# A change to a kernel

A Trainium2 kernel in raw Bass. Each change is traced through the code before it is run; then its result is given, and at the end why.

## The inputs

From the reference program:

~~~python
D_MODEL = 1024
BATCH = 1
SEQ = 256
DEPTH = 2
DEC_BATCH = 8
DEC_SEQ = 8
PAST_LEN = 2048
PAGE_SIZE = 128
POOL_GROUPS = 4
POOL_GROUP_DIM = 128
POOL_WIDTH = POOL_GROUPS * POOL_GROUP_DIM
POOL_WINDOWS = (2, 4, 8, 16)
POOL_BUF = max(POOL_WINDOWS) - 1
POOL_OUT_GROUP = D_MODEL // POOL_GROUPS
CONV_WIDTH = 512
CONV_KERNEL = 31
CONV_BUF = CONV_KERNEL - 1
DN_HEADS = 4
DN_DK = 128
DN_DV = 128
DN_QK = DN_HEADS * DN_DK
DN_V = DN_HEADS * DN_DV
QKV_WIDTH = 2 * DN_QK + DN_V
SHORT_KERNEL = 4
SHORT_BUF = SHORT_KERNEL - 1
CHUNK = 64
N_BRANCH = 3
POOL_OFF = 0
CONV_A_OFF = POOL_OFF + POOL_WIDTH
CONV_B_OFF = CONV_A_OFF + CONV_WIDTH
QKV_OFF = CONV_B_OFF + CONV_WIDTH
Z_OFF = QKV_OFF + QKV_WIDTH
DNA_OFF = Z_OFF + DN_V
DNB_OFF = DNA_OFF + DN_HEADS
GATE_OFF = DNB_OFF + DN_HEADS
IN_COLS = GATE_OFF + N_BRANCH * D_MODEL
D_FF = 2816
N_EXPERTS = 8
TOP_K = 2
D_FF_EXPERT = 1408
N_DENSE = (DEPTH + 1) // 2
N_MOE = DEPTH // 2
DEEPNORM_ALPHA = (2 * DEPTH) ** 0.25
~~~

The reference program's inputs, by name, type and shape:

~~~text
x_prompt: float32 [1, 256, 1024]
x_sample: float32 [8, 8, 1024]
state_pool: float32 [2, 8, 15, 512]
state_conv: float32 [2, 8, 30, 512]
state_qkv_conv: float32 [2, 8, 3, 1536]
state_delta: float32 [2, 8, 4, 128, 128]
w_in: float32 [2, 1024, 6664]
w_pool: float32 [2, 4, 128, 256]
pool_scale: float32 [2, 1024]
w_dw: float32 [2, 31, 512]
b_dw: float32 [2, 512]
conv_ln_g: float32 [2, 512]
conv_ln_b: float32 [2, 512]
w_conv_out: float32 [2, 512, 1024]
w_short: float32 [2, 4, 1536]
a_log: float32 [2, 4]
dt_bias: float32 [2, 4]
dn_norm_g: float32 [2, 128]
w_dn_out: float32 [2, 512, 1024]
w_out: float32 [2, 1024, 1024]
ln1_g: float32 [2, 1024]
ln1_b: float32 [2, 1024]
ffn_wg: float32 [1, 1024, 2816]
ffn_wu: float32 [1, 1024, 2816]
ffn_wd: float32 [1, 2816, 1024]
w_router: float32 [1, 1024, 8]
b_router: float32 [1, 8]
moe_wg: float32 [1, 8, 1024, 1408]
moe_wu: float32 [1, 8, 1024, 1408]
moe_wd: float32 [1, 8, 1408, 1024]
ln2_g: float32 [2, 1024]
ln2_b: float32 [2, 1024]
~~~

## The kernel

This version passes the check below. Parts that the changes do not touch are left out, as marked.

~~~python
import numpy as np
DEPTH, D, SEQ, NSEQ, TS = 2, 1024, 256, 8, 8
T = SEQ + NSEQ * TS
KT = D // 128
H = 4
CK, SK_, PB = 31, 4, 15
CB, SB = CK - 1, SK_ - 1
FT = 11
NE = 8
CAP = 128
ALPHA = (2 * DEPTH) ** 0.25
CHUNK = 64
# ... lines 13 to 17 left out
N_QKV, N_AB, N_POOL, N_Z, N_G, N_YP, N_YC, N_YD, N_WO = 12, 8, 4, 4, 24, 1, 4, 4, 8
# ... lines 19 to 23 left out
U_YC = U_YP + N_YP
U_YD = U_YC + N_YC
U_WO = U_YD + N_YD
# ... lines 27 to 43 left out
NPAR = _at
# ... lines 45 to 53 left out
def build(nc, io):
# ... lines 55 to 60 left out
    with ctx:
# ... lines 62 to 87 left out
        (cxp, cxs, pxp, pxs, E1) = lay(EXT, ("cxp", [128, H, CB + SEQ], f32), ("cxs", [128, H, NSEQ, CB + TS], f32),
                                       ("pxp", [128, H, PB + SEQ], f32), ("pxs", [128, H, NSEQ, PB + TS], f32))
        (Ss, E2) = lay(EXT, ("Ss", [128, H, NSEQ, 128], f32))
        (qxp, qxs, qh, qT, kT, vT, Z, S, oT, tp, ts, TEMP) = lay(
            max(E1, E2), ("qxp", [128, 2, SB + SEQ], f32), ("qxs", [128, 2, NSEQ, SB + TS], f32),
            ("qh", [128, 12, NSEQ, SB], f32),
            ("qT", [128, H, T], f32), ("kT", [128, H, T], f32), ("vT", [128, H, T], f32), ("Z", [128, H, T], f32),
            ("S", [128, H, 128], f32), ("oT", [128, H, T], f32),
            ("tp", [128, 12, SB], f32), ("ts", [128, 12, NSEQ, SB], f32))
        (NT, YY, vb, kb, eg, aT, decT, dif, cacc, XX, T1, NN, kd, yb, E3) = lay(
            TEMP, *[(n, [128, H, 128], f32) for n in ("NT", "YY", "vb", "kb", "eg", "aT", "decT")],
            ("dif", [128, H, T], f32),
            ("cacc", [128, H, T], f32), *[(n, [128, H, 128], f32) for n in ("XX", "T1", "NN", "kd")],
            ("yb", [128, 2, T], f32))
        gb, dec, uu, wT, vn, tt = XX, YY, XX, T1, NN, yb
        (vblk, _) = lay(E3 - size([1, 2, T]) - 4 * size([1, H, 128]), ("vblk", [64, NSEQ, 128], f32))
# ... lines 104 to 107 left out
        (Hh, Hl, acc, gbc, sg, hf, E6) = lay(HT, ("Hh", [128, FT, T], f32r), ("Hl", [128, FT, T], f32r),
                                             ("acc", [128, KT, T], f32), ("gbc", [128, NE, T], f32),
                                             ("sg", [128, 2, T], f32), ("hf", [128, 2, T], f32))
# ... lines 111 to 123 left out
        def sem(name):
            return ctx.enter_context(nc.semaphore(name))
        def C(name, rows=128):
            o, w = CON[name]
            return con[0:rows, o:o + w]
        def ones(rows=128, n=128):
            return C("ones", rows).broadcast_to([rows, n])
        def picked(i):
            o, _ = CON["pick"]
            return con[:, o + 7 - i:o + 15 - i]
        def spread(i):
            return C("ident", 8)[:, i:i + 1].broadcast_to([8, 128])
        def P(l, name, i=0):
            o, _ = PAR[name]
            return par[:, l, o + i:o + i + 1]
        def over(ap, n):
# ... lines 140 to 146 stand in the diff
        hist_zero, vch, ach = sem("hist_zero"), sem("vch"), sem("ach")
        qc_done, qt_done, qs_done, sqr_done = sem("qc_done"), sem("qt_done"), sem("qs_done"), sem("sqr_done")
        ssq_done, nrm_root, nrm_inv = sem("ssq_done"), sem("nrm_root"), sem("nrm_inv")
        tails_done = sem("tails_done")
# ... lines 151 to 157 stand in the diff
        yp_done, mix_done = sem("yp_done"), sem("mix_done")
        dmm, d_act, d_dve = sem("dmm"), sem("d_act"), sem("d_dve")
        gb_made, dif_made, kdec_made, eg_made = sem("gb_made"), sem("dif_made"), sem("kdec_made"), sem("eg_made")
        arg_made, dec_made, xy0_made = sem("arg_made"), sem("dec_made"), sem("xy0_made")
        s_zero, rms_sq, rms_sum, rms_inv, o_made = sem("s_zero"), sem("rms_sq"), sem("rms_sum"), sem("rms_inv"), sem("o_made")
        vblk_made = sem("vblk_made")
        fraw_in = [sem(f"fraw_in{i}") for i in range(5)]
        f_hi, f_lo, f_done = sem("f_hi"), sem("f_lo"), sem("f_done")
        f_silu, f_uev, f_dev, f_h = sem("f_silu"), sem("f_uev"), sem("f_dev"), sem("f_h")
        f_hhi, f_hlo, acc_init = sem("f_hhi"), sem("f_hlo"), sem("acc_init")
# ... lines 168 to 218 left out
        def number(l, t, name):
            return l * len(PROD) + [(a, b) for a, b, _ in PROD].index((t, name))
# ... lines 221 to 223 left out
        def read(l, t, name):
            return consumed(number(l, t, name))
        def dbank(j):
            return PS[4 + j % 4]
        SPL, NSPL = {"d": 0, "c": 4, "o": 8, "m": 12, "x1": 20, "x2": 28}, 36
        def split(l, name, i):
            return 8 + l * NSPL + SPL[name] + i + 1
        def x_split(l):
            return 8 if l == 0 else split(l - 1, "x2", 7)
# ... lines 233 to 238 stand in the diff
            return (conv_dve, l * PTAP + i + 1) if i < PTAP else (tap_added, tap_at(l, i, CK - 1))
        def tap_at(l, i, k):
            return (l * (4 - PTAP) + i - PTAP) * CK + k + 1
# ... lines 242 to 274 left out
        STEPS = []
        def whole(u):
            return [("part", (u, p)) for p in range(4)] + [("unit", u)]
        for u in range(N_QKV):
            STEPS += whole(u) + [("qconv", u)]
            STEPS += [("qact", u - 1)] if u else []
            STEPS += [("ssq", u - 2)] if 2 <= u < 10 else []
            STEPS += [("ab", 0)] if u == 3 else []
            STEPS += [("root", 0)] if u == 10 else []
# ... lines 284 to 292 stand in the diff
        STEPS += [("qact", 11)] + fill[:8]
        fill = fill[8:]
# ... lines 295 to 302 left out
        def ready(s):
            if s[0] == "pool":
                return ("unit", U_POOL + s[1][0]) in STEPS
            return s[1][1] > 0 or ("glu", s[1][0]) in STEPS
        CHAIN = [(t, n) for t, n, _ in PROD if n != "rs" and not (t == 2 and n[0] in "bs")]
        total, done = sum(weight(n) for _, n in CHAIN), 0.0
        early = sum(weight(n) for t, n in CHAIN if t < 2)
# ... lines 310 to 317 stand in the diff
                    STEPS += [todo.pop(0)]
        assert not fill and not taps and not ptaps
        STEPS += [("delta", (2, "rs"))] + whole(U_YD - 2)
        for i in range(H):
# ... lines 322 to 337 stand in the diff
                    m, c = divmod(n - 3, NB)
                    sp.wait_ge(w_lo, m * NU + min(2 * c + 2, NU))
                w = min(2, NU - 2 * b)
                sp.dma_start(raw[:, n % 3, 0:w, :], io["w_mix"][l, :, 2 * b:2 * b + w, :]).then_inc(raw_in[n % 3], 16)
            def load_experts(l):
                lo, hi = e_range(l)
                with sp.Fori(lo, hi) as e:
                    for i in range(FU):
                        sp.wait_ge(f_lo, e * FU + (i + 1))
                        k = KT if i < 2 * FT else FT
                        if l == 0:
                            o = i * UNIT if i < 2 * FT else 2 * FT * UNIT + (i - 2 * FT) * FUNIT
                            src = io["w_ffn"][bass.ds(e, 1), :, o:o + k * 128].rearrange("e p n -> p (e n)")
                            dst = fraw[:, i % 5, 0:k * 128]
                        else:
                            w = io["w_moe"][bass.ds(e - lo, 1)].rearrange("e p n -> p (e n)")
                            if i < 2 * FT:
                                o, n, c = (i % 2) * MG * FUNIT, FUNIT, i // 2
                            else:
                                o, n, c = (MG + MU) * FUNIT, D, i - 2 * FT
# ... lines 358 to 370 stand in the diff
                    if b == (U_G + 20) // 2:
                        sp.wait_ge(glu_done, 4 * (l + 1))
                        sp.wait_ge(*evicted(l, U_Z))
                        sp.wait_ge(tails_done, 12 * (l + 1))
                        for dst, src in ((io["o_conv_p"][l], cxp[:, :, SEQ:]), (io["o_conv_s"][l], cxs[:, :, :, :]),
                                         (io["o_pool_p"][l], pxp[:, :, SEQ:]), (io["o_pool_s"][l], pxs[:, :, :, :]),
                                         (io["o_qkv_p"][l], tp[:, :, :]), (io["o_qkv_s"][l], ts[:, :, :, :])):
                            sp.dma_start(dst, src).then_inc(out_done, 16)
                    if b == (U_YP + 2) // 2:
                        sp.wait_ge(d_made, 8 * (l + 1))
                        sp.wait_ge(*conved(l, PTAP - 1))
# ... lines 382 to 390 left out
                sp.wait_ge(split_lo, split(l, "m", 7))
                if l == 0:
                    load_experts(l)
                else:
                    with sp.Fori(0, NE) as e:
                        for i in range(MN):
                            sp.wait_ge(*m_rest_before(e, i))
                            o = min(i, MG + MU) * FUNIT + max(i - MG - MU, 0) * D
                            sp.dma_start(mraw[:, i % MRAW, 0:mwidth(i)],
                                         io["w_moe"][bass.ds(e, 1), :, o:o + mwidth(i)].rearrange("e p n -> p (e n)"))\
                                .then_inc(m_raw[i % MRAW], 16)
# ... lines 402 to 408 stand in the diff
        def _(pool):
            def expert_rests(l):
                with pool.Fori(*e_range(l)) as e:
                    for i in range(FU):
                        w = UNIT if i < 2 * FT else FUNIT
                        pool.wait_ge(f_hi, e * FU + (i + 1))
                        pool.tensor_tensor(fl[:, i % 3, 0:w], fraw[:, i % 5, 0:w],
                                           fh[:, i % 3, 0:w].bitcast(f32), ALU.subtract).then_inc(f_lo, 1)
            def rest(n):
                if n >= DEPTH * NU:
                    return
                l, u = divmod(n, NU)
                b = l * NB + u // 2
                pool.wait_ge(w_hi, n + 1)
                pool.tensor_tensor(Wl[:, n % 3, :], raw[:, b % 3, u % 2, :],
                                   Wh[:, n % 3, :].bitcast(f32), ALU.subtract).then_inc(w_lo, 1)
# ... lines 425 to 460 left out
        def _(act):
            steps = [0]
            def link(ins):
                steps[0] += 1
                ins.then_inc(ach, 1)
                act.wait_ge(ach, steps[0])
            def head(n):
                if n >= DEPTH * NU:
                    return
                l, u = divmod(n, NU)
                b = l * NB + u // 2
                act.wait_ge(raw_in[b % 3], (b // 3 + 1) * 16)
                if n >= 3:
                    act.wait_ge(unit_done, n - 2)
                act.activation(Wh[:, n % 3, :], raw[:, b % 3, u % 2, :], ACT.Copy).then_inc(w_hi, 1)
            def unit(l, u):
# ... lines 477 to 480 left out
                pr, sa = bank[:, 0:SEQ], bank[:, SEQ:T].rearrange("p (b t) -> p b t", b=NSEQ)
                if u < U_AB:
                    if u >= 2:
# ... lines 484 to 490 stand in the diff
                    act.activation(qxp[:, u % 2, SB:], pr, ACT.Copy)
                    act.activation(qxs[:, u % 2, :, SB:], sa, ACT.Copy).then_inc(evict_act, 1)
                elif u < U_POOL:
                    i = (u - U_AB) // 2
                    if (u - U_AB) % 2 == 0:
                        act.activation(cxp[:, i, CB:], pr, ACT.Copy, scale=0.5)
                        act.activation(cxs[:, i, :, CB:], sa, ACT.Copy, scale=0.5).then_inc(evict_act, 1)
                    else:
                        if i:
                            act.wait_ge(glu_done, l * 4 + i)
                        act.activation(std[:, :], bank[:, 0:T], ACT.Tanh, scale=0.5).then_inc(evict_act, 1)
# ... lines 502 to 526 left out
            def tap(l, i, k):
# ... lines 528 to 533 left out
                dst = cacc[:, i, :] if k == 0 else G[:, 20 + n % 4, :]
# ... lines 535 to 537 left out
                ins = act.activation(dst[:, SEQ:T].rearrange("p (b t) -> p b t", b=NSEQ), cxs[:, i, :, k:k + TS], f,
                                     scale=w, **kw)
# ... lines 540 to 545 left out
            def qact(l, i):
                dst = (qT, kT, vT)[i // 4][:, i % 4, :]
# ... lines 548 to 559 left out
            def ab_part(l):
# ... lines 561 to 567 left out
                act.activation(tmp3[:, 1, :, :], tmp3[:, 1, :, :], ACT.Ln, bias=1.0).then_inc(ab_act, 1)
                act.activation(tmp3[:, 2, 0, :], par[:, l, PAR["a_log"][0]:PAR["a_log"][0] + 4], ACT.Exp).then_inc(ab_act, 1)
                act.activation(sc[:, 1, :, :], ab[:, :, 4:8], ACT.Tanh, scale=0.5).then_inc(ab_act, 1)
            def ln(l, w):
                k, n0 = 8, ln_at(l, w)
                src = (None, X, acc)[w]
                for m in range(k):
                    act.wait_ge(ln_cent, n0 + m + 1)
                    if m >= 2:
                        act.wait_ge(ln_sqs, sqs_at(l, w) + m - 1)
                    act.activation(sq[:, m % 2, :], src[:, m, :], ACT.Square).then_inc(ln_sq, 1)
# ... lines 579 to 603 stand in the diff
                    act.wait_ge(d_made, l * 8 + 2 * i + 2)
                    act.activation(Xh[:, 4 + i, :], dif[:, i, :], ACT.Copy).then_inc(split_hi, 1)
            def csplit(l):
                for m in range(4):
                    act.wait_ge(csilu, l * 4 + m + 1)
                    act.activation(Xh[:, m, :], cacc[:, m, :], ACT.Copy, scale=0.5).then_inc(split_hi, 1)
            def delta(l, t, name):
# ... lines 611 to 664 left out
            def mix(l, m):
# ... lines 666 to 705 left out
            def experts():
                for q in range(0, 12, 2):
                    t, half, lo = q // 4, q // 2 % 2, q % 2
# ... lines 709 to 715 left out
                def gathered(e, n):
                    act.wait_ge(m_g, e * 4 + (n + 1))
                    dst = (xeh if n == 0 else xel)[:, 0:4, :]
# ... lines 719 to 725 left out
                with act.Fori(0, NE) as e:
# ... lines 727 to 730 left out
                    for i in range(MN):
# ... lines 732 to 738 left out
                        if i == 7 + SCAT:
                            act.wait_ge(m_pt, e + 1)
                            act.activation(gslot[:, :], PS[6][:, T:T + 1], ACT.Copy)
                            act.activation(PT[:, :], PS[6][:, 0:T], ACT.Copy).then_inc(m_ptc, 1)
                        if i == MG + MU - 1:
                            gathered(e + 1, 0)
                            gathered(e + 1, 2)
                            for c in range(3):
                                k = min(4, FT - 4 * c)
                                act.wait_ge(m_t, e * 3 + (c + 1))
                                act.activation(hTh[:, 4 * c:4 * c + k, :],
# ... lines 750 to 760 stand in the diff
                        part(l, *x)
                    elif kind == "unit":
# ... lines 763 to 767 left out
                    elif kind == "ab":
                        ab_part(l)
# ... lines 770 to 776 stand in the diff
                        csplit(l)
                    elif kind == "ln":
                        ln(l, x)
                    elif kind == "delta":
                        delta(l, *x)
                    elif kind == "rms":
# ... lines 783 to 790 stand in the diff
                    router(l)
# ... lines 792 to 798 stand in the diff
                head((l + 1) * NU)
                head((l + 1) * NU + 1)
        @block.tensor
        def _(pe):
# ... lines 803 to 806 left out
            def part(l, u, p):
                n = l * NU + u
# ... lines 809 to 824 stand in the diff
                    if p == 0:
                        pe.wait_ge(split_lo, split(l, "d", 3))
                    for m in (2 * p, 2 * p + 1):
                        bank_free(pe, l, g + m)
                        c = slice(128 * m, 128 * m + 128)
                        mm3(gbank(l, g + m)[:, 0:T], hi[:, c], lo[:, c], Xh[:, 4 + m // 2, :], Xl[:, 4 + m // 2, :],
# ... lines 831 to 835 left out
                else:
                    k0 = 0 if u < U_YD else 4
                    m = p // 2
                    if p == 0 and u in (U_YC, U_YD):
                        pe.wait_ge(split_lo, split(l, "c" if u < U_YD else "o", 3))
                    if p % 2 == 0:
                        bank_free(pe, l, g + m)
                    for k in (2 * (p % 2), 2 * (p % 2) + 1):
                        c = slice(512 * m + 128 * k, 512 * m + 128 * k + 128)
                        ins = mm3(gbank(l, g + m)[:, 0:T], hi[:, c], lo[:, c], Xh[:, k0 + k, :], Xl[:, k0 + k, :],
                                  k == 0, k == 3)
# ... lines 847 to 852 stand in the diff
                for t in range(3):
                    for k in range(KT):
                        ins = pe.matmul(PS[6][0:rows(t), 8 * t:8 * t + 8], X[:, k, cols(t)], wab[:, k, :],
                                        start=(k == 0), stop=(k == KT - 1))
                ins.then_inc(ab_done, 1)
            def ln(l, w):
                k, n0 = 8, ln_at(l, w)
                src = (None, X, acc)[w]
                if w == 1:
                    pe.wait_ge(*read(l, 2, "s31"))
# ... lines 863 to 873 left out
            def delta(l, t, name):
# ... lines 875 to 916 left out
                elif name in ("kt", "vt"):
# ... lines 918 to 920 left out
                    src = kT if name == "kt" else vT
# ... lines 922 to 996 left out
                else:
                    h, half = int(name[1]), int(name[2])
# ... lines 999 to 1018 left out
            def experts():
                for q in range(12):
                    t, half, lo = q // 4, q // 2 % 2, q % 2
# ... lines 1022 to 1036 left out
                def gather(e, n):
                    src, half = (xth if n < 2 else xtl), n % 2
# ... lines 1039 to 1107 left out
            def ffn(l):
                lo, hi = e_range(l)
                with pe.Fori(lo, hi) as e:
                    for i in range(FU):
# ... lines 1112 to 1119 left out
                            pe.wait_ge(f_dev, e * 8 + (8 + p - 2 * FT + 1))
                        pe.wait_ge(f_lo, e * FU + (5 + i + 1))
                        if i == 2 * FT:
# ... lines 1123 to 1128 stand in the diff
                        ins.then_inc(f_done, 1)
            pe.sem_inc(m_done, MN)
            pe.sem_inc(m_ylo, 1)
            pe.sem_inc(m_acc, 2)
            pe.sem_inc(f_done, 3)
# ... lines 1134 to 1140 stand in the diff
                        part(l, *x)
# ... lines 1142 to 1158 stand in the diff
                        ffn(l)
                ln(l, 2)
        @block.vector
        def _(dve):
# ... lines 1163 to 1167 left out
            def link(ins):
                dve.wait_ge(vch, step(ins))
            def seqs(ap):
                return ap.rearrange("p (b t) -> p b t", b=NSEQ)
            def qconv(l, i):
                dst = (qT, kT, vT)[i // 4][:, i % 4, :]
# ... lines 1174 to 1176 left out
                for k in range(SK_):
                    w = P(l, "w_short", SK_ * i + k)
                    for part in (0, 1):
                        src = qxp[:, s, k:k + SEQ] if part == 0 else qxs[:, s, :, k:k + TS]
# ... lines 1181 to 1191 left out
            def qact(l, i):
                dst = (qT, kT, vT)[i // 4][:, i % 4, :]
# ... lines 1194 to 1222 left out
            def pool(l, i, part):
# ... lines 1224 to 1226 left out
                if True:
                    src = pxp[:, i, :] if part == 0 else pxs[:, i, :, :]
# ... lines 1229 to 1249 left out
            def tap(l, i, k):
                w = P(l, "w_dw", CK * i + k)
                for part in (0, 1):
                    src = cxp[:, i, k:k + SEQ] if part == 0 else cxs[:, i, :, k:k + TS]
# ... lines 1254 to 1265 left out
            def ln(l, w):
                k, n0 = 8, ln_at(l, w)
                src = (None, X, acc)[w]
                dve.wait_ge(ln_sum, 2 * l + w)
                for m in range(k):
                    if w == 1:
                        dve.wait_ge(*evicted(l, FIRST[U_WO + m]))
                    else:
                        dve.wait_ge(acc_ready, l + 1)
                    dve.scalar_tensor_tensor(out=src[:, m, :], in0=PS[6][:, 0:T], scalar=-1.0 / (128 * k), in1=src[:, m, :],
                                             op0=ALU.mult, op1=ALU.add).then_inc(ln_cent, 1)
# ... lines 1277 to 1300 stand in the diff
                    dve.tensor_tensor(Xl[:, 4 + i, :], dif[:, i, :], Xh[:, 4 + i, :].bitcast(f32), ALU.subtract)\
                        .then_inc(split_lo, 1)
            def csplit(l):
                for m in range(4):
                    dve.wait_ge(split_hi, split(l, "c", m))
                    dve.scalar_tensor_tensor(out=Xl[:, m, :], in0=cacc[:, m, :], scalar=0.5,
                                             in1=Xh[:, m, :].bitcast(f32), op0=ALU.mult, op1=ALU.subtract)\
                        .then_inc(split_lo, 1)
            def delta(l, t, name):
# ... lines 1310 to 1322 left out
                if name[0] == "n":
                    i = int(name[1])
                    dst = (qT if i < 4 else kT)[:, i % 4, :]
# ... lines 1326 to 1369 left out
                elif name == "A":
                    link(dve.tensor_tensor(decT[0:r, :, 0:r], decT[0:r, :, 0:r], over(C("cum_" + p, r), H), ALU.mult))
                    dve.wait_ge(*read(l, 0, "n3"))
                    dst = eg[:, :, :] if t < 2 else wT[:, :, 64:128]
# ... lines 1374 to 1404 left out
                elif name == "p":
                    dve.wait_ge(*read(l, t, "u"))
# ... lines 1407 to 1409 left out
                    dve.tensor_tensor(at[0], at[0], both[:, :, :, 0, :], ALU.subtract).then_inc(inc, 1)
                elif name == "o":
                    dve.wait_ge(*read(l, t, "p"))
                    dve.tensor_tensor(oT[:, :, cols(t)], oT[:, :, cols(t)], b4, ALU.add).then_inc(inc, 1)
                elif name == "v":
                    dve.wait_ge(*read(l, t, "v"))
# ... lines 1416 to 1429 stand in the diff
                                         op0=ALU.mult, op1=ALU.mult).then_inc(o_made, 1)
                dve.wait_ge(split_hi, split(l, "o", h))
                dve.tensor_tensor(Xl[:, 4 + h, :], oT[:, h, :], Xh[:, 4 + h, :].bitcast(f32), ALU.subtract)\
                    .then_inc(split_lo, 1)
            def part(l, u, p):
                if u != U_YP:
                    return
                for m in (2 * p, 2 * p + 1):
                    dve.wait_ge(*evicted(l, FIRST[U_YP] + m))
                    dve.scalar_tensor_tensor(out=G[:, m, :], in0=G[:, m, :], scalar=1.0, in1=yb[:, m % 2, :],
                                             op0=ALU.add, op1=ALU.mult).then_inc(yp_done, 1)
# ... lines 1441 to 1455 left out
            def mix(l, m):
# ... lines 1457 to 1470 left out
            def ffn(l):
                lo, hi = e_range(l)
                def rest(e, j):
                    dve.wait_ge(f_hhi, e * FT + (j + 1))
                    dve.tensor_tensor(Hl[:, j, :], hf[:, j % 2, :], Hh[:, j, :].bitcast(f32), ALU.subtract).then_inc(f_hlo, 1)
# ... lines 1476 to 1526 left out
            def experts():
                for q in range(1, 12, 2):
                    t, half = q // 4, q // 2 % 2
# ... lines 1530 to 1557 left out
                def gathered(e, n):
                    dve.wait_ge(m_g, e * 4 + (n + 1))
                    dst = (xeh if n == 1 else xel)[:, 4:8, :]
# ... lines 1561 to 1571 left out
                def add(e, m):
# ... lines 1573 to 1585 left out
                with dve.Fori(0, NE) as e:
# ... lines 1587 to 1590 left out
                    for i in range(MN):
# ... lines 1592 to 1600 left out
                        if i == MG + MU - 1:
# ... lines 1602 to 1609 left out
                            for c in range(3):
                                k = min(4, FT - 4 * c)
                                dve.wait_ge(m_thi, e * 3 + (c + 1))
                                dve.tensor_tensor(hTl[:, 4 * c:4 * c + k, :],
                                                  PS[3 + c][:, 0:128 * k].rearrange("p (k n) -> p k n", k=k),
                                                  hTh[:, 4 * c:4 * c + k, :].bitcast(f32), ALU.subtract).then_inc(m_tlo, 1)
                y_full(NE)
                y_rest(NE)
# ... lines 1618 to 1627 stand in the diff
                        part(l, *x)
                    elif kind == "unit":
# ... lines 1630 to 1639 left out
                        root(l)
                    elif kind == "pool":
                        pool(l, *x)
# ... lines 1643 to 1649 stand in the diff
                        csplit(l)
                    elif kind == "ln":
                        ln(l, x)
                    elif kind == "delta":
                        if x == (0, "gc"):
                            if l:
# ... lines 1656 to 1671 stand in the diff
                ln(l, 2)
def _constants():
    i, j = np.arange(128)[:, None], np.arange(128)[None, :]
# ... lines 1675 to 1694 left out
    put("before", np.tile((np.arange(NE)[None, :] < np.arange(NE)[:, None]).astype(np.float32).ravel(), (128, 1)))
# ... lines 1696 to 1698 left out
def kernel(**inputs):
# ... lines 1700 to 1708 left out
    mix, wab = [], []
    for l in L:
        w = a["w_in"][l]
        pool, ca, cb, qkv, z = w[:, 0:512], w[:, 512:1024], w[:, 1024:1536], w[:, 1536:3072], w[:, 3072:3584]
# ... lines 1713 to 1729 left out
    par = np.zeros((128, DEPTH, NPAR), np.float32)
    for l in L:
        for name, v in (("w_dw", _tiles(a["w_dw"][l]).transpose(0, 2, 1)), ("b_dw", _tiles(a["b_dw"][l])),
                        ("cg", _tiles(a["conv_ln_g"][l])), ("cb", _tiles(a["conv_ln_b"][l])),
                        ("w_short", _tiles(a["w_short"][l]).transpose(0, 2, 1)), ("pscale", _tiles(a["pool_scale"][l])),
                        ("dn_g", _tiles(a["dn_norm_g"][l])), ("ln1_g", _tiles(a["ln1_g"][l])), ("ln1_b", _tiles(a["ln1_b"][l])),
                        ("ln2_g", _tiles(a["ln2_g"][l])), ("ln2_b", _tiles(a["ln2_b"][l])),
# ... lines 1737 to 1743 left out
    arrays = {
        "x": x.reshape(T, KT, 128).transpose(2, 1, 0), "con": _constants(), "par": par,
        "w_router": a["w_router"][0].reshape(KT, 128, NE).transpose(1, 0, 2), "b_router": np.tile(a["b_router"][0], (128, 1)),
# ... lines 1747 to 1758 left out
    io = {k: nc.dram_tensor(k, v.shape, mybir.dt.from_np(v.dtype), kind="ExternalInput").ap() for k, v in arrays.items()}
    io |= {k: nc.dram_tensor(k, s, mybir.dt.float32, kind="ExternalOutput").ap() for k, s in outs.items()}
# ... lines 1761 to 1772 left out
~~~

## The check

Each version is built for the chip and then run in the instruction-level simulator with its race detector on. The run must end, and the outputs must be finite and agree with the reference within bounds. A version can fail by a data race, a semaphore race, a deadlock, NaN or inf, wrong values, a read of memory that it has not written, or a refusal by the build. The simulator fills memory that was never written with NaN and refuses most reads of bytes that still belong to an earlier tile. The race detector takes semaphore waits and drains, with what follows from them, as order. Queue order serves between TensorE's matmuls and transposes, except in the row-tile case below; on another engine it does not order a compute instruction's write after an earlier compute instruction's read, whatever the distance. It also counts as data races, when nothing orders them, two engines on one PSUM bank and 32-partition quadrant, reads included; two matmuls from different row tiles of one tiling mode into one bank and quadrant; and two Pool instructions in which different Q7 cores both read or both write the same 16 partitions, the cores being counted from each operand's start partition. A wait on an engine's compute instruction covers its earlier compute instructions. Most reads of SBUF or PSUM bytes last written under another tensor's name are refused, padding included.

## Change 1, to the kernel above

~~~diff
--- before.py
+++ after.py
@@ -140,7 +140,8 @@
             return ap.unsqueeze(1).broadcast_to([ap.shape[0], n, ap.shape[1]])
         def along(ap, n):
             return ap.unsqueeze(2).broadcast_to([ap.shape[0], ap.shape[1], n])
-        in_ready, state_in, ss_in, out_done = sem("in_ready"), sem("state_in"), sem("ss_in"), sem("out_done")
+        x_in, par_in, con_in, qh_in = sem("x_in"), sem("par_in"), sem("con_in"), sem("qh_in")
+        state_in, ss_in, out_done = sem("state_in"), sem("ss_in"), sem("out_done")
         raw_in = [sem(f"raw_in{i}") for i in range(3)]
         w_hi, w_lo, unit_done = sem("w_hi"), sem("w_lo"), sem("unit_done")
         evict_act, evict_dve = sem("evict_act"), sem("evict_dve")
@@ -151,7 +152,7 @@
         ab_done, ab_copied, ab_act, ab_dve = sem("ab_done"), sem("ab_copied"), sem("ab_act"), sem("ab_dve")
         glu_done, conv_dve, tap_made, tap_added, z_done, d_made = sem("glu_done"), sem("conv_dve"), sem("tap_made"), sem("tap_added"), sem("z_done"), sem("d_made")
         ln_sum, ln_cent, ln_sq, ln_sqs = sem("ln_sum"), sem("ln_cent"), sem("ln_sq"), sem("ln_sqs")
-        ln_std, ln_norm, aff_done = sem("ln_std"), sem("ln_norm"), sem("aff_done")
+        ln_std, ln_norm, aff_done, caff_done = sem("ln_std"), sem("ln_norm"), sem("aff_done"), sem("caff_done")
         yp_seen = sem("yp_seen")
         csig, csilu = sem("csig"), sem("csilu")
         split_hi, split_lo = sem("split_hi"), sem("split_lo")
@@ -233,6 +234,10 @@
         LNT = [4, 8, 8]
         def ln_at(l, w):
             return l * sum(LNT) + sum(LNT[:w])
+        def shifts(l, w):
+            return 16 * l + 8 * (w - 1)
+        def router_next(l, w):
+            return (l, w) == (DEPTH - 1, 1)
         def sqs_at(l, w):
             return ln_at(l, w) - l - (w > 0)
         def conved(l, i):
@@ -284,9 +289,9 @@
         fill = []
         for u in range(U_AB, U_YD - 2):
             if u == U_YP:
-                fill += [("dsplit", 0)]
+                fill += [("dsplit", 0), ("gap", 0), ("gap", 0)]
             if u == U_YC:
-                fill += [("csplit", 0)]
+                fill += [("csplit", 0), ("gap", 0)]
             fill += whole(u)
             if U_AB <= u < U_POOL and (u - U_AB) % 2:
                 fill += [("glu", (u - U_AB) // 2)]
@@ -310,8 +315,8 @@
         queues = [(fill, len(fill), 0.0, total), (taps, len(taps), 5.0, early), (ptaps, len(ptaps), 8.0, early)]
         for t, n in CHAIN:
             STEPS += [("delta", (t, n))]
-            if n == "cv":
-                STEPS += [("cnorm", 0)]
+            if t == 2 and n in ("cv", "t1", "y1", "t2"):
+                STEPS += [("cnorm", ("cv", "t1", "y1", "t2").index(n))]
             done += weight(n)
             for todo, count, lo, hi in queues:
                 while todo and count - len(todo) < count * (done - lo) / (hi - lo) and (todo is fill or ready(todo[0])):
@@ -322,16 +327,13 @@
             STEPS += [("delta", (2, f"b{i}")), ("rms", i)]
         STEPS += whole(U_YD - 1)
         for i in range(4):
-            STEPS += whole(U_YD + i)
-        STEPS += [("mix", i) for i in range(8)]
+            STEPS += whole(U_YD + i) + ([("mix", 2 * i - 2), ("mix", 2 * i - 1)] if i else [])
+        STEPS += [("mix", 6), ("mix", 7)]
         for i in range(8):
-            STEPS += whole(U_WO + i) + [("delta", (2, f"s{i // 2}{i % 2}"))]
+            STEPS += ([("vblk", i // 2)] if i % 2 == 0 else []) + whole(U_WO + i) + [("delta", (2, f"s{i // 2}{i % 2}"))]
         STEPS += [("ln", 1)]
         @block.sync
         def _(sp):
-            for dst, src in ((X[:, :, :], io["x"]), (con[:, :], io["con"]), (wrt[:, :, :], io["w_router"]),
-                             (par[:, :, :], io["par"]), (brt[:, :], io["b_router"])):
-                sp.dma_start(dst, src).then_inc(in_ready, 16)
             def load_block(l, b):
                 n = l * NB + b
                 if n >= 3:
@@ -358,13 +360,21 @@
                             src = w[:, o:o + k * n].rearrange("p (k n) -> p k n", n=n)[:, :, 128 * c:128 * c + 128]
                             dst = fraw[:, i % 5, 0:k * 128].rearrange("p (k n) -> p k n", n=128)
                         sp.dma_start(dst, src).then_inc(fraw_in[i % 5], 16)
+            sp.dma_start(X[:, 0:4, :], io["x"][:, 0:4, :]).then_inc(x_in, 16)
             for l in range(DEPTH):
-                for b in range(2):
-                    load_block(l, b)
-                if l:
+                load_block(l, 0)
+                if l == 0:
+                    sp.dma_start(X[:, 4:8, :], io["x"][:, 4:8, :]).then_inc(x_in, 16)
+                    sp.dma_start(par[:, :, :], io["par"]).then_inc(par_in, 16)
+                else:
                     sp.wait_ge(split_lo, x_split(l))
-                for dst, src in ((wab[:, :, :], io["w_ab"][l]), (qh[:, :, :, :], io["st_qkv"][l]),
-                                 (cxs[:, :, :, :], io["st_conv"][l]), (pxs[:, :, :, :], io["st_pool"][l])):
+                sp.dma_start(qh[:, :, :, :], io["st_qkv"][l]).then_inc(qh_in, 16)
+                load_block(l, 1)
+                if l == 0:
+                    for dst, src in ((con[:, :], io["con"]), (wrt[:, :, :], io["w_router"]), (brt[:, :], io["b_router"])):
+                        sp.dma_start(dst, src).then_inc(con_in, 16)
+                for dst, src in ((wab[:, :, :], io["w_ab"][l]), (cxs[:, :, :, :], io["st_conv"][l]),
+                                 (pxs[:, :, :, :], io["st_pool"][l])):
                     sp.dma_start(dst, src).then_inc(state_in, 16)
                 for b in range(2, NB):
                     load_block(l, b)
@@ -402,7 +412,7 @@
                     with sp.If(overflow(sp)):
                         sp.wait_ge(m_acc, 2 + 8 * (NE + 1))
                         load_experts(l)
-            sp.wait_ge(aff_done, DEPTH * sum(LNT))
+            sp.wait_ge(aff_done, shifts(DEPTH, 1))
             sp.dma_start(io["y"], X[:, :, :]).then_inc(out_done, 16)
             sp.wait_ge(out_done, (NOUT * DEPTH + 1) * 16)
         @block.gpsimd
@@ -484,7 +494,11 @@
                         act.wait_ge(qc_done, l * 12 + u - 1)
                     if u == 0:
                         act.wait_ge(hist_zero, 4 * (l + 1))
-                        act.wait_ge(state_in, 64 * (l + 1))
+                        act.wait_ge(qh_in, 16 * (l + 1))
+                    if u == 5:
+                        act.wait_ge(state_in, 48 * (l + 1))
+                        act.wait_ge(par_in, 16)
+                        act.wait_ge(con_in, 48)
                     act.activation(qxs[:, u % 2, :, 0:SB], qh[:, u, :, :], ACT.Copy)
                     act.activation(tp[:, u, :], bank[:, SEQ - SB:SEQ], ACT.Copy)
                     act.activation(ts[:, u, :, :], sa[:, :, TS - SB:TS], ACT.Copy).then_inc(tails_done, 1)
@@ -579,25 +593,31 @@
                 act.wait_ge(ln_sqs, sqs_at(l, w) + k)
                 act.activation(std[:, :], PS[7][:, 0:T], ACT.Sqrt, scale=1.0 / (128 * k),
                                bias=(4e-5 if w == 1 else 1e-5)).then_inc(ln_std, 1)
-                gname, bname = (None, ("ln1_g", "ln1_b"), ("ln2_g", "ln2_b"))[w]
+                if (l, w) == (DEPTH - 1, 2):
+                    return
                 for m in range(k):
-                    act.wait_ge(ln_norm, n0 + m + 1)
-                    act.activation(X[:, m, :], X[:, m, :], ACT.Identity, scale=P(l, gname, m), bias=P(l, bname, m))\
-                        .then_inc(aff_done, 1)
-                if (l, w) != (DEPTH - 1, 2):
-                    act.wait_ge(aff_done, n0 + k)
-                    for m in range(k):
+                    if router_next(l, w):
+                        act.wait_ge(aff_done, shifts(l, w) + m + 1)
                         act.activation(Xh[:, m, :], X[:, m, :], ACT.Copy).then_inc(split_hi, 1)
-            def cnorm(l):
-                for m in range(4):
-                    act.wait_ge(ln_norm, ln_at(l, 0) + m + 1)
-                    act.activation(cacc[:, m, :], cacc[:, m, :], ACT.Identity, scale=P(l, "cg", m), bias=P(l, "cb", m))\
-                        .then_inc(aff_done, 1)
-                for m in range(4):
-                    act.wait_ge(aff_done, ln_at(l, 0) + m + 1)
-                    if m >= 2:
+                    else:
+                        act.wait_ge(ln_norm, n0 + m + 1)
+                        act.activation(Xh[:, m, :], X[:, m, :], ACT.Identity, bias=P(l, ("ln1_b", "ln2_b")[w - 1], m))\
+                            .then_inc(split_hi, 1)
+            def cnorm(l, stage):
+                if stage == 1:
+                    for m in range(4):
+                        act.wait_ge(ln_norm, ln_at(l, 0) + m + 1)
+                        act.activation(cacc[:, m, :], cacc[:, m, :], ACT.Identity, scale=P(l, "cg", m), bias=P(l, "cb", m))\
+                            .then_inc(caff_done, 1)
+                if stage == 2:
+                    for m in range(4):
+                        act.wait_ge(caff_done, l * 4 + m + 1)
+                        if m < 2:
+                            act.activation(sq[:, m, :], cacc[:, m, :], ACT.Tanh, scale=0.5).then_inc(csig, 1)
+                if stage == 3:
+                    for m in (2, 3):
                         act.wait_ge(csilu, l * 4 + m - 1)
-                    act.activation(sq[:, m % 2, :], cacc[:, m, :], ACT.Tanh, scale=0.5).then_inc(csig, 1)
+                        act.activation(sq[:, m % 2, :], cacc[:, m, :], ACT.Tanh, scale=0.5).then_inc(csig, 1)
             def dsplit(l):
                 act.wait_ge(unit_done, l * NU + U_YP)
                 for i in range(4):
@@ -750,11 +770,12 @@
                                                PS[3 + c][:, 0:128 * k].rearrange("p (k n) -> p k n", k=k), ACT.Copy)\
                                     .then_inc(m_thi, 1)
                 y_head(NE)
-            act.wait_ge(in_ready, 80)
             for m in range(KT):
+                if m % 4 == 0:
+                    act.wait_ge(x_in, 16 if m < 4 else 32)
                 act.activation(Xh[:, m, :], X[:, m, :], ACT.Copy).then_inc(split_hi, 1)
-            head(0)
-            head(1)
+                if m % 4 == 3:
+                    head(m // 4)
             for l in range(DEPTH):
                 for kind, x in STEPS:
                     if kind == "part":
@@ -770,7 +791,7 @@
                     elif kind == "ptap":
                         tap(l, *x)
                     elif kind == "cnorm":
-                        cnorm(l)
+                        cnorm(l, x)
                     elif kind == "dsplit":
                         dsplit(l)
                     elif kind == "csplit":
@@ -783,8 +804,6 @@
                         rms(l, x)
                     elif kind == "mix":
                         mix(l, x)
-                act.wait_ge(aff_done, ln_at(l, 2))
-                act.activation(acc[:, :, :], X[:, :, :], ACT.Copy, scale=ALPHA).then_inc(acc_init, 1)
                 if l == 0:
                     ffn(l)
                 else:
@@ -792,7 +811,6 @@
                     experts()
                     with act.If(overflow(act)):
                         act.wait_ge(m_acc, 2 + 8 * (NE + 1))
-                        act.activation(acc[:, :, :], X[:, :, :], ACT.Copy, scale=ALPHA).then_inc(acc_init, 1)
                         gates_everywhere()
                         ffn(l)
                 ln(l, 2)
@@ -809,16 +827,16 @@
                 g = FIRST[u]
                 hi, lo = Wh[:, n % 3, :], Wl[:, n % 3, :]
                 if p == 0:
-                    if u == 0:
-                        pe.wait_ge(split_lo, x_split(l))
                     pe.wait_ge(w_lo, n + 1)
                 if u < U_YP or u >= U_WO:
                     xh, xl = (Xh, Xl) if u < U_YP else (Mh, Ml)
                     if p == 0:
-                        if u == U_WO:
-                            pe.wait_ge(split_lo, split(l, "m", 7))
                         bank_free(pe, l, g)
                     for k in (2 * p, 2 * p + 1):
+                        if u == 0:
+                            pe.wait_ge(split_lo, x_split(l) - KT + k + 1)
+                        if u == U_WO:
+                            pe.wait_ge(split_lo, split(l, "m", k))
                         c = slice(128 * k, 128 * k + 128)
                         ins = mm3(gbank(l, g)[:, 0:T], hi[:, c], lo[:, c], xh[:, k, :], xl[:, k, :], k == 0, k == KT - 1)
                 elif u == U_YP:
@@ -847,6 +865,8 @@
                 if p == 3:
                     ins.then_inc(unit_done, 1)
             def ssq(l, i):
+                if (l, i) == (0, 0):
+                    pe.wait_ge(con_in, 48)
                 pe.wait_ge(sqr_done, l * 8 + i + 1)
                 pe.matmul(PS[4][0:8, 0:T], picked(i), sq[:, i % 2, :], start=(i == 0), stop=(i == 7)).then_inc(ssq_done, 1)
             def ab_part(l):
@@ -1123,6 +1143,8 @@
                             pe.wait_ge(f_hlo, e * FT + (2 + FT))
                         n, xh, xl = (KT, Xh, Xl) if i < 2 * FT else (FT, Hh, Hl)
                         for k in range(n):
+                            if i == 0:
+                                pe.wait_ge(split_lo, split(l, "x1", k))
                             c = slice(128 * k, 128 * k + 128)
                             ins = mm3(PS[i % 6][:, 0:T], fh[:, i % 3, c], fl[:, i % 3, c], xh[:, k, :], xl[:, k, :],
                                       k == 0, k == n - 1)
@@ -1134,7 +1156,6 @@
             pe.sem_inc(f_uev, 2)
             pe.sem_inc(f_hlo, 2)
             pe.sem_inc(f_dev, 8)
-            pe.wait_ge(in_ready, 80)
             for l in range(DEPTH):
                 for kind, x in STEPS:
                     if kind == "part":
@@ -1142,17 +1163,20 @@
                     elif kind == "ssq":
                         ssq(l, x)
                     elif kind == "ab":
-                        pe.wait_ge(state_in, 64 * (l + 1))
+                        pe.wait_ge(state_in, 48 * (l + 1))
+                        if l:
+                            pe.wait_ge(aff_done, shifts(l, 1))
                         ab_part(l)
                     elif kind == "ln":
                         ln(l, x)
                     elif kind == "delta":
                         delta(l, *x)
-                pe.wait_ge(split_lo, split(l, "x1", 7))
                 if l == 0:
                     ffn(l)
                 else:
+                    pe.wait_ge(aff_done, shifts(l, 2))
                     router(l)
+                    pe.wait_ge(split_lo, split(l, "x1", 7))
                     experts()
                     with pe.If(overflow(pe)):
                         gates_everywhere()
@@ -1277,24 +1301,51 @@
                 dve.wait_ge(ln_std, 2 * l + w)
                 dve.wait_ge(ln_cent, n0 + k)
                 link(dve.reciprocal(rstd[:, :], std[:, :]))
-                for m in range(k):
-                    dve.tensor_tensor(X[:, m, :], src[:, m, :], rstd[:, :], ALU.mult).then_inc(ln_norm, 1)
-                if (l, w) != (DEPTH - 1, 2):
+                gain, bias = ("ln1_g", "ln1_b") if w == 1 else ("ln2_g", "ln2_b")
+                def scaled(m):
+                    dve.scalar_tensor_tensor(out=X[:, m, :], in0=src[:, m, :], scalar=P(l, gain, m), in1=rstd[:, :],
+                                             op0=ALU.mult, op1=ALU.mult).then_inc(ln_norm, 1)
+                def shifted(m):
+                    dve.wait_ge(ln_norm, n0 + m + 1)
+                    dve.tensor_scalar(X[:, m, :], X[:, m, :], P(l, bias, m), None, ALU.add).then_inc(aff_done, 1)
+                def rest(m):
+                    dve.wait_ge(split_hi, split(l, "x1" if w == 1 else "x2", m))
+                    dve.scalar_tensor_tensor(out=Xl[:, m, :], in0=X[:, m, :], scalar=P(l, bias, m),
+                                             in1=Xh[:, m, :].bitcast(f32), op0=ALU.add, op1=ALU.subtract).then_inc(split_lo, 1)
+                if (l, w) == (DEPTH - 1, 2) or router_next(l, w):
                     for m in range(k):
-                        dve.wait_ge(split_hi, split(l, "x1" if w == 1 else "x2", m))
-                        dve.tensor_tensor(Xl[:, m, :], X[:, m, :], Xh[:, m, :].bitcast(f32), ALU.subtract)\
-                            .then_inc(split_lo, 1)
-            def cnorm(l):
+                        scaled(m)
+                    for m in range(k):
+                        shifted(m)
+                    if w == 1:
+                        for m in range(k):
+                            dve.wait_ge(split_hi, split(l, "x1", m))
+                            dve.tensor_tensor(Xl[:, m, :], X[:, m, :], Xh[:, m, :].bitcast(f32), ALU.subtract)\
+                                .then_inc(split_lo, 1)
+                else:
+                    scaled(0)
+                    for m in range(1, k):
+                        scaled(m)
+                        rest(m - 1)
+                    rest(k - 1)
+                    for m in range(k):
+                        shifted(m)
+            def acc_start(l):
+                dve.wait_ge(aff_done, shifts(l, 2))
+                dve.tensor_scalar(acc[:, :, :], X[:, :, :], ALPHA, None, ALU.mult).then_inc(acc_init, 1)
+            def cnorm(l, stage):
                 n0 = ln_at(l, 0)
-                dve.wait_ge(*read(l, 2, "cv"))
-                dve.wait_ge(ln_cent, n0 + 4)
-                link(dve.reciprocal(rstd[:, :], std[:, :]))
-                for m in range(4):
-                    dve.tensor_tensor(cacc[:, m, :], cacc[:, m, :], rstd[:, :], ALU.mult).then_inc(ln_norm, 1)
-                for m in range(4):
-                    dve.wait_ge(csig, l * 4 + m + 1)
-                    dve.scalar_tensor_tensor(out=cacc[:, m, :], in0=sq[:, m % 2, :], scalar=1.0, in1=cacc[:, m, :],
-                                             op0=ALU.add, op1=ALU.mult).then_inc(csilu, 1)
+                if stage == 0:
+                    dve.wait_ge(*read(l, 2, "cv"))
+                    dve.wait_ge(ln_cent, n0 + 4)
+                    link(dve.reciprocal(rstd[:, :], std[:, :]))
+                    for m in range(4):
+                        dve.tensor_tensor(cacc[:, m, :], cacc[:, m, :], rstd[:, :], ALU.mult).then_inc(ln_norm, 1)
+                if stage == 3:
+                    for m in range(4):
+                        dve.wait_ge(csig, l * 4 + m + 1)
+                        dve.scalar_tensor_tensor(out=cacc[:, m, :], in0=sq[:, m % 2, :], scalar=1.0, in1=cacc[:, m, :],
+                                                 op0=ALU.add, op1=ALU.mult).then_inc(csilu, 1)
             def dsplit(l):
                 for i in range(4):
                     dve.wait_ge(split_hi, split(l, "d", i))
@@ -1416,14 +1467,14 @@
                 elif name[0] == "s":
                     h, half = int(name[1]), int(name[2])
                     q = slice(4 * half, 4 * half + 4)
-                    if half == 0:
-                        dve.wait_ge(dmm, j)
-                        dve.tensor_tensor(vblk[:, :, :], over(vn[0:64, h, :], NSEQ), along(C("ind_s", 64), 128), ALU.mult)\
-                            .then_inc(vblk_made, 1)
-                        link(dve.tensor_tensor(Ss[:, h, :, :], Ss[:, h, :, :], along(gs[:, h, :], 128), ALU.mult))
                     dve.wait_ge(dmm, j + 1)
                     dve.tensor_tensor(Ss[:, h, q, :], Ss[:, h, q, :], b[:, :].rearrange("p (n d) -> p n d", n=4), ALU.add)\
                         .then_inc(inc, 1)
+            def vblk_of(l, h):
+                dve.wait_ge(dmm, number(l, 2, f"s{h}0"))
+                dve.tensor_tensor(vblk[:, :, :], over(vn[0:64, h, :], NSEQ), along(C("ind_s", 64), 128), ALU.mult)\
+                    .then_inc(vblk_made, 1)
+                link(dve.tensor_tensor(Ss[:, h, :, :], Ss[:, h, :, :], along(gs[:, h, :], 128), ALU.mult))
             def rms(l, h):
                 dve.wait_ge(*read(l, 2, f"b{h}"))
                 dve.scalar_tensor_tensor(out=oT[:, h, :], in0=oT[:, h, :], scalar=0.5, in1=Z[:, h, :],
@@ -1618,10 +1669,10 @@
                 for m in range(8):
                     add(NE, m)
                 dve.wait_ge(m_acc, 2 + 8 * (NE + 1))
-            dve.wait_ge(in_ready, 80)
             for m in range(KT):
                 dve.wait_ge(split_hi, m + 1)
                 dve.tensor_tensor(Xl[:, m, :], X[:, m, :], Xh[:, m, :].bitcast(f32), ALU.subtract).then_inc(split_lo, 1)
+            dve.wait_ge(par_in, 16)
             for l in range(DEPTH):
                 for kind, x in STEPS:
                     if kind == "part":
@@ -1643,7 +1694,7 @@
                     elif kind == "tap":
                         tap(l, *x)
                     elif kind == "cnorm":
-                        cnorm(l)
+                        cnorm(l, x)
                     elif kind == "dsplit":
                         dsplit(l)
                     elif kind == "csplit":
@@ -1656,16 +1707,21 @@
                                 dve.wait_ge(out_done, l * NOUT * 16)
                             dve.memset(S[:, :, :], 0.0).then_inc(s_zero, 1)
                         delta(l, *x)
+                    elif kind == "vblk":
+                        vblk_of(l, x)
                     elif kind == "rms":
                         rms(l, x)
                     elif kind == "mix":
                         mix(l, x)
                 if l == 0:
+                    acc_start(l)
                     ffn(l)
                 else:
                     router(l)
+                    acc_start(l)
                     experts()
                     with dve.If(overflow(dve)):
+                        acc_start(l)
                         gates_everywhere()
                         ffn(l)
                 dve.sem_inc(acc_ready, 1)
~~~

### Trace

1. Hunks in order.
- Semaphores: `in_ready` is split into `x_in`, `par_in`, `con_in`; `qh_in` and `caff_done` are added. `shifts`, `router_next` are new.
- STEPS: gap steps are added, `cnorm` becomes four stages, mixes move between the U_YD units, and `vblk` steps precede U_WO units.
- SP: X arrives in two DMAs on `x_in`; par, qh, con, wrt, brt and the states move. The final wait becomes `shifts(DEPTH, 1)`.
- ACT: input waits change; `ln` writes Xh with bias; `cnorm` is staged; the prologue waits on halves of X; both `acc` writes are removed.
- PE: `split_lo` waits are per k; `con_in` and `aff_done` waits are added; `in_ready` is gone.
- DVE: `ln` becomes scaled/rest/shifted; `acc_start`, staged `cnorm` and `vblk_of` are added; the prologue waits on `par_in`.

2. State counts. Three DMAs now increment `state_in` per layer (wab, cxs, pxs), giving 48, and both readers wait `48 * (l + 1)`. `qh_in` gets 16 per layer. `con_in` gets con, wrt and brt, 48 in all, and each printed reader waits for all 48. A full-sum wait cannot be met by a subset, so these hold.

3. X load. SP runs `sp.dma_start(X[:, 0:4, :], ...).then_inc(x_in, 16)`, then `load_block(0, 0)`. There n = 0, so `if n >= 3` is not taken and nothing blocks. Then comes `sp.dma_start(X[:, 4:8, :], ...).then_inc(x_in, 16)`. No SP wait lies between, so both DMAs are in flight on one semaphore. ACT waits `x_in, 16 if m < 4 else 32`. Can the 16 be met by anything but the first DMA? The Trainium skill's DMA page says a DMA's increment is up to sixteen separate +1 writes from engines that finish independently. It also says that two in-flight DMAs sharing a semaphore let the later one's early completions fill the count. Nine from the first half and seven from the second make 16 while part of X[:, 0:4] is still in flight. Being on one SP queue does not help, since that page denies FIFO completion per issuing engine. The wait at 32 for m = 4 is sound; the one at m = 0 is not. Nothing before ACT's m = 0 read closes this: the old line waited for all 80.

4. Neighbours in the prologue. `head(0)` follows m = 3 and waits `raw_in[0]` itself. DVE's Xl follows `split_hi`, so DVE inherits the same weak order for X. DVE then waits `par_in, 16`, a single DMA, before `qconv` reads par. PE u = 0 waits `x_split(0) - 8 + k + 1`, or k + 1, and w_lo; x_split(0) = 8, so the numbers fit.

5. `ln` counts. For l = 0: w = 1 adds 8 to `aff_done`, w = 2 adds 8. For l = 1: w = 1 adds 8 and w = 2 adds 8, a total of 32. `shifts(0,2)` = 8, `shifts(1,1)` = 16, `shifts(1,2)` = 24 and `shifts(2,1)` = 32. Each matches its reader, including ACT's `shifts(1,1) + m + 1` in the router case.

6. `ln` in place, l = 0, w = 1. DVE order: scaled(0), scaled(1), rest(0), scaled(2), rest(1), ..., scaled(7), rest(6), rest(7), shifted(0..7). Does anything let shifted(m) write X before ACT has read it? rest(7) waits for ACT's m = 7 copy, which covers all earlier ones. Is DVE's own read in rest(m) ordered before shifted(m)? rest(7)'s wait implies ACT saw `ln_norm` n0 + 8, so scaled(7) ended, and with it rest(0) to rest(5). rest(6) and rest(7) come after scaled(7). shifted(6) and shifted(7) wait only `ln_norm` n0 + 7 and n0 + 8. Under the check's rule queue order on DVE does not order a write after an earlier read, so nothing printed orders shifted(6) and shifted(7) after rest(6) and rest(7), a possible second fault later in the run.

7. `acc_start`: it waits for every shift, then writes acc on DVE with immediate ALPHA, SBUF to SBUF, which is legal. `acc_init` still rises once per use. Its readers are in lines left out. In the overflow branch it follows DVE's `m_acc` wait.

8. `cnorm`. Stage 0 produces `ln_norm`; ACT stage 1 waits for it. ACT stage 2 waits `caff_done` l * 4 + m + 1 for all four m and fills sq[0], sq[1]. At stage 3 ACT waits `csilu` l * 4 + 1 for m = 2, and DVE supplies it after `csig` l * 4 + 1. ACT at m = 3 needs `csilu` l * 4 + 2, also supplied. No cycle appears, provided the names stand in this order in PROD, which is left out.

9. vblk. `vblk_of(l, h)` waits `dmm` at `number(l, 2, "s{h}0")`, the same j as before, so PE has finished with the previous vblk. For h = 1 PE's s01 precedes the step in STEPS. Gap steps match no printed branch. Mixes 2i-2 and 2i-1 follow unit U_YD + i with i ≥ 1, after the unit giving columns 2i-2 and 2i-1; the body of `mix` is left out.

10. PE per-k waits. `split(l, "x1", k)` at i = 0 rises to k = 7 before any later unit. Layer 1 waits for index 7 before `experts`. The counts are monotone.

11. Ranking. One fault stands, and a second is possible. The `x_in` wait at 16 comes at ACT's first instruction and can be met by increments of either of two unordered DMAs, which is a semaphore race by definition. The unordered DVE write after read on X[:, 6] and X[:, 7] comes only at the end of layer 0's first `ln`. The forecast is that the run stops on the semaphore race at `x_in`, with a data race as the alternative should DMA increments be taken as ordered.

Verdict before the run: it fails with a semaphore race (chance of passing: 10 in 100).

### Result

The version failed with a semaphore race.

~~~text
SemaphoreRace: Activation (I-2043) waits for semaphore $100 x_in >= 16, which can be met by SP (I-137) (incremented it to 16) and also by SP (I-139) (incremented it to 32): on hardware the wait may pass after either.
~~~

## Trying a fix

Step 3 found it: the message's `$100 x_in >= 16` is ACT's wait at m = 0, and SP I-137 and I-139 are the X[:, 0:4] and X[:, 4:8] loads. Each half needs its own semaphore. Step 6's write after read by `shifted` needs a wait on `split_lo` and is mended too.

~~~diff
--- before.py
+++ after.py
@@ -141,5 +141,6 @@
         def along(ap, n):
             return ap.unsqueeze(2).broadcast_to([ap.shape[0], ap.shape[1], n])
-        x_in, par_in, con_in, qh_in = sem("x_in"), sem("par_in"), sem("con_in"), sem("qh_in")
+        x_in = [sem(f"x_in{i}") for i in range(2)]
+        par_in, con_in, qh_in = sem("par_in"), sem("con_in"), sem("qh_in")
         state_in, ss_in, out_done = sem("state_in"), sem("ss_in"), sem("out_done")
         raw_in = [sem(f"raw_in{i}") for i in range(3)]
@@ -361,9 +362,9 @@
                             dst = fraw[:, i % 5, 0:k * 128].rearrange("p (k n) -> p k n", n=128)
                         sp.dma_start(dst, src).then_inc(fraw_in[i % 5], 16)
-            sp.dma_start(X[:, 0:4, :], io["x"][:, 0:4, :]).then_inc(x_in, 16)
+            sp.dma_start(X[:, 0:4, :], io["x"][:, 0:4, :]).then_inc(x_in[0], 16)
             for l in range(DEPTH):
                 load_block(l, 0)
                 if l == 0:
-                    sp.dma_start(X[:, 4:8, :], io["x"][:, 4:8, :]).then_inc(x_in, 16)
+                    sp.dma_start(X[:, 4:8, :], io["x"][:, 4:8, :]).then_inc(x_in[1], 16)
                     sp.dma_start(par[:, :, :], io["par"]).then_inc(par_in, 16)
                 else:
@@ -773,5 +774,5 @@
             for m in range(KT):
                 if m % 4 == 0:
-                    act.wait_ge(x_in, 16 if m < 4 else 32)
+                    act.wait_ge(x_in[m // 4], 16)
                 act.activation(Xh[:, m, :], X[:, m, :], ACT.Copy).then_inc(split_hi, 1)
                 if m % 4 == 3:
@@ -1329,4 +1330,5 @@
                         rest(m - 1)
                     rest(k - 1)
+                    dve.wait_ge(split_lo, split(l, "x1" if w == 1 else "x2", k - 1))
                     for m in range(k):
                         shifted(m)
~~~

Each X semaphore now has one DMA, so 16 can mean only that half, and the load still arrives in two parts. The wait on `split_lo` equals the count that `rest(7)` brings, the same number that `x_split(1)` uses after w = 2, so it should not deadlock. One more semaphore is taken. The larger risk is another ordering fault in left-out lines, such as a reader of `acc`, of `Ss` or of an input whose wait moved. Chance of passing: 69 in 100.

The patched version passed the check.

The run confirms the two-semaphore repair, which cures the fault and keeps both halves of the load. The cause's "needs a wait on `split_lo`" is not shown: both mends ran together. That wait adds more order than the fault required, and holds every shift until `rest(7)` has ended. The forecast's larger risk was a guess at left-out lines. The patched version was not run on a chip.

## Why change 1 failed

For a wait for at least a count of DMA increments, an increment that the wait does not count must be ordered after the wait, or after the increments that it counts. The message reports a breach of that rule: neither order holds for the increments of the X[:, 4:8] load. The Trainium skill's DMA page gives the hardware reason: engines finish independently, and completion is not FIFO per issuing engine. A chip can be harmed, since ACT could copy stale X into Xh. Before the change, 80 on `in_ready` was the sum of five input DMAs.

The trace in hindsight. Step 3 decided it, with the right lines and count.

Of step 6's second fault this much follows from the printed lines: no printed wait orders rest(6) and rest(7) before shifted(6) and shifted(7). No run reported it as a data race. What a chip would do there is not shown.

Step 2 closes too quickly: 48 on `state_in` and 16 on `qh_in` are half of the two-layer sums, 96 and 32. `sp.wait_ge(split_lo, x_split(l))` before layer 1's DMAs separates the layers.

Steps 8 and 9 rest on the left-out order of PROD and body of `mix`.

To carry over. When several DMAs share a semaphore, check for each wait for part of the total whether a DMA that it does not count can already be in flight, with nothing that orders its increments after those that the wait counts; issue from one queue does not order their completions.
